# A change to a kernel

A Trainium2 kernel in Tile. Each change is traced through the code before it is run; then its result is given, and at the end why.

## The inputs

From the reference program:

~~~python
D_MODEL = 1024
BATCH = 1
SEQ = 1024
DEPTH = 1
SB_HEADS = 8
SB_HEAD_DIM = 128
SB_WIDTH = SB_HEADS * SB_HEAD_DIM
SB_BLOCK = 128
GDN_HEADS = 8
GDN_HEAD_DIM = 128
GDN_WIDTH = GDN_HEADS * GDN_HEAD_DIM
GDN_CONV = 4
GDN_CHUNK = 64
PEER_HEADS = 8
PEER_N_KEYS = 128
PEER_N_EXPERTS = PEER_N_KEYS * PEER_N_KEYS
PEER_D_KEY = 256
PEER_HALF = PEER_D_KEY // 2
PEER_TOPK = 16
PEER_TOKEN_BLOCK = 128
IN_WIDTH = 3 * SB_WIDTH + 3 * GDN_WIDTH + GDN_WIDTH + 2 * GDN_HEADS + 2 * D_MODEL
EPS = 1e-6
kernel_name = "hybrid_stickbreak_gdn_peer_block"
_drawn_inputs = setup_inputs
def setup_inputs(seed: int = 0) -> dict:
    key = jax.random.key(seed)
    ks = jax.random.split(key, 20)
    f32 = jnp.float32
    nrm = lambda k, shape, scale: jax.random.normal(k, shape, f32) * scale
    gain = lambda k, shape: 1.0 + 0.02 * jax.random.normal(k, shape, f32)
    dt = jnp.exp(jax.random.uniform(ks[7], (DEPTH, GDN_HEADS), f32, np.log(1e-3), np.log(1e-1)))
    return {
        "x": jax.random.normal(ks[0], (BATCH, SEQ, D_MODEL), f32),
        "mix_norm_w": gain(ks[1], (DEPTH, D_MODEL)),
        "w_in": nrm(ks[2], (DEPTH, D_MODEL, IN_WIDTH), D_MODEL ** -0.5),
        "sb_q_norm_w": gain(ks[3], (DEPTH, SB_HEAD_DIM)),
        "sb_k_norm_w": gain(ks[4], (DEPTH, SB_HEAD_DIM)),
        "gdn_conv_w": nrm(ks[5], (DEPTH, GDN_CONV, 3 * GDN_WIDTH), GDN_CONV ** -0.5),
        "gdn_a_log": jnp.log(jax.random.uniform(ks[6], (DEPTH, GDN_HEADS), f32, 1.0, 16.0)),
        "gdn_dt_bias": dt + jnp.log(-jnp.expm1(-dt)),
        "gdn_out_norm_w": gain(ks[8], (DEPTH, GDN_HEAD_DIM)),
        "w_branch_sb": nrm(ks[9], (DEPTH, SB_WIDTH, D_MODEL), SB_WIDTH ** -0.5),
        "w_branch_gdn": nrm(ks[10], (DEPTH, GDN_WIDTH, D_MODEL), GDN_WIDTH ** -0.5),
        "w_out": nrm(ks[11], (DEPTH, D_MODEL, D_MODEL), D_MODEL ** -0.5),
        "ffn_norm_w": gain(ks[12], (DEPTH, D_MODEL)),
        "peer_w_q": nrm(ks[13], (DEPTH, D_MODEL, PEER_HEADS * PEER_D_KEY), D_MODEL ** -0.5),
        "peer_keys1": nrm(ks[14], (DEPTH, PEER_HEADS, PEER_N_KEYS, PEER_HALF), PEER_HALF ** -0.5),
        "peer_keys2": nrm(ks[15], (DEPTH, PEER_HEADS, PEER_N_KEYS, PEER_HALF), PEER_HALF ** -0.5),
        "peer_u": nrm(ks[16], (DEPTH, PEER_N_EXPERTS, D_MODEL), D_MODEL ** -0.5),
        "peer_v": nrm(ks[17], (DEPTH, PEER_N_EXPERTS, D_MODEL), PEER_TOPK ** -0.5),
    }
def setup_inputs(seed=0):
    import zlib
    import numpy as np
    out = dict(_drawn_inputs(seed))
    spreads = {}
    factors = {'mix_norm_w': 2.896,
     'sb_q_norm_w': 7.777,
     'sb_k_norm_w': 7.49,
     'gdn_out_norm_w': 4.96,
     'ffn_norm_w': 24.874}
    for name, (base, spread) in spreads.items():
        noise = np.random.default_rng([zlib.crc32(name.encode()), seed]).standard_normal(out[name].shape)
        drawn = base * np.exp(spread * noise) if base else spread * noise
        out[name] = __import__('jax').numpy.asarray(drawn.astype(out[name].dtype))
    for name, factor in factors.items():
        out[name] = (out[name] * factor).astype(out[name].dtype)
    return out
~~~

## The kernel

This version passes the check below. Parts that the changes do not touch are left out, as marked.

~~~python
from contextlib import ExitStack
import numpy as np
import concourse.bass as bass
import concourse.tile as tile
# ... lines 5 to 10 stand in the diff
OP = mybir.AluOpType
AX = mybir.AxisListType
PSUM = bass.MemoryType.PSUM
DRAM = bass.MemoryType.DRAM
P = 128
D = 1024
S = 1024
H = 8
TH = 512
NTB = TH // P
KD = D // P
CB = 256
EPS = 1e-6
# ... lines 24 to 26 left out
C_BA = 7168
C_GS, C_GG = 7184, 8208
class Block:
    def __init__(self, tc, ins, out):
        self.tc, self.nc, self.i, self.out, self.tok = tc, tc.nc, ins, out, 0
    def acts(self, ins):
        self.tc.stamp_issue_order_token(ins.ins, f"acttab{self.tok}")
    def back_to_exp(self):
        self.acts(self.nc.scalar.preload_act_table_set("natural_log_exp_and_others"))
        self.tok += 1
    def split(self, hi, lo, src, scale=None):
        nc = self.nc
        if scale is None:
            nc.scalar.copy(hi, src)
            nc.vector.tensor_tensor(lo, src, hi.bitcast(F32), op=OP.subtract)
        else:
            nc.scalar.activation(hi, src, AF.Copy, scale=scale)
            nc.vector.scalar_tensor_tensor(lo, src, scale, hi.bitcast(F32), op0=OP.mult, op1=OP.subtract)
    def mm3(self, out, l, r, first, last):
        mm = self.nc.tensor.matmul
        mm(out, l[0], r[0], start=first, stop=False)
        mm(out, l[0], r[1], start=False, stop=False)
        mm(out, l[1], r[0], start=False, stop=last)
    def rsqrt(self, out, x, pool, n):
        nc = self.nc
        a = pool.tile([P, n], F32, name="rs_a")
        nc.scalar.activation(a, x, AF.Ln)
        nc.scalar.activation(a, a, AF.Exp, scale=-0.5)
        b = pool.tile([P, n], F32, name="rs_b")
        nc.vector.tensor_tensor(b, a, a, op=OP.mult)
        nc.vector.tensor_tensor(b, b, x, op=OP.mult)
        nc.vector.tensor_scalar(b, b, -0.5, 1.5, op0=OP.mult, op1=OP.add)
        nc.vector.tensor_tensor(out, a, b, op=OP.mult)
# ... lines 60 to 69 stand in the diff
            self.mm3(out, [a[:, k, j * P:(j + 1) * P] for a in w], [a[:, k] for a in x], k == 0, k == KD - 1)
    def proj_N(self, out, w, x, tb):
        for k in range(KD):
            self.mm3(out, [a[:, k, tb * P:(tb + 1) * P] for a in x], [a[:, k] for a in w], k == 0, k == KD - 1)
    def consts(self, cp, tp):
        nc, i = self.nc, self.i
        jp = tp.tile([P, P], I32, name="jp")
        nc.gpsimd.iota(jp, pattern=[[1, P]], base=0, channel_multiplier=-1)
        self.ident = cp.tile([P, P], F32, name="ident")
# ... lines 79 to 89 stand in the diff
        self.ntri = cp.tile([P, P], F32R, name="ntri")
        nc.vector.tensor_scalar(self.ntri, jp, 0.0, -1.0, op0=OP.is_le, op1=OP.mult)
        self.nones = cp.tile([P, P], F32R, name="nones")
# ... lines 93 to 97 left out
        jj = tp.tile([P, P], I32, name="jj")
        nc.gpsimd.iota(jj, pattern=[[1, P]], base=0, channel_multiplier=0)
# ... lines 100 to 106 stand in the diff
            self.lev.append(m)
        def col(name, src, n):
# ... lines 109 to 115 stand in the diff
        self.gow = col("gow", i["gdn_out_norm_w"].rearrange("o p -> p o"), 1)
        self.convw = cp.tile([P, 4, 24], F32, name="convw")
# ... lines 118 to 127 left out
        self.iota16 = cp.tile([P, 16], F32, name="iota16")
# ... lines 129 to 131 left out
        self.iota128 = cp.tile([P, P], F32, name="iota128")
# ... lines 133 to 135 left out
        self.expert = [cp.tile([P, P], I32, name=f"expert{b}") for b in range(S // P) if b not in self.ef]
        self.state = cp.tile([P, H, P], F32, name="state")
        nc.vector.memset(self.state, 0.0)
        self.halo = cp.tile([P, 24, 3], F32, name="halo")
# ... lines 140 to 192 stand in the diff
        return o
    def sb_v(self, hx, pair):
        w = self.load_w(self.i["w_in"][0], C_V + pair * CB)
        v = self.qkv.tile([P, NTB, CB], F32, name="v")
        for tb in range(NTB):
            if tb % 2 == 0:
                ps2 = self.pmm.tile([P, 2, CB], F32, name="mm")
            self.proj_N(ps2[:, tb % 2], w, hx, tb)
            if tb % 2 == 1:
                self.nc.scalar.copy(v[:, tb - 1:tb + 1], ps2)
        return v
# ... lines 204 to 210 stand in the diff
            diag = rel >= 0
            c0 = rel * P if diag else 0
            d1 = c0 + P if diag else 0
# ... lines 214 to 238 stand in the diff
            mm(po[:, c0:], vs[j], a[:, c0:], start=first, stop=True, skip_group_check=True)
            if not last:
                mm(pc[:, c0:], self.nones, hi[:, c0:], start=first, stop=True, skip_group_check=True)
# ... lines 242 to 245 left out
    def stick_breaking(self, half, hx):
        nc = self.nc
        for pair in range(H // 2):
            k = self.sb_qk(hx, pair, C_K, self.kw, "k")
            q = self.sb_qk(hx, pair, C_Q, self.qw, "q")
            v = self.sb_v(hx, pair)
# ... lines 252 to 280 stand in the diff
        nc.scalar.activation(beta, ps[:, :, 0:H], AF.Exp, scale=-1.0)
        nc.vector.tensor_scalar(beta, beta, 1.0, None, op0=OP.add)
# ... lines 283 to 285 left out
        nc.scalar.activation(e, e, AF.Exp, scale=-1.0)
        nc.scalar.activation(e, e, AF.Ln, bias=1.0)
        nc.vector.scalar_tensor_tensor(a, a, 0.0, e, op0=OP.max, op1=OP.add)
        nc.vector.tensor_tensor(g, a, self.nega[:, None, :].to_broadcast([P, NTB, H]), op=OP.mult)
        ps2 = self.pmm.tile([P, 2, n], F32, name="mm")
        nc.tensor.matmul(ps2[:, 0], self.tri_incl, f(g), start=True, stop=True)
        nc.tensor.matmul(ps2[:, 1], self.ones, f(g), start=True, stop=True)
        G = {"beta": beta}
# ... lines 294 to 301 left out
        nc.vector.tensor_scalar(f(G["neg_eg"]), f(G["eg"]), -1.0, None, op0=OP.mult)
        return G
    def gdn_proj(self, half, hx, pair):
        nc, pool = self.nc, self.sp
        res = [{}, {}]
        for nm, col in (("q", C_GQ), ("k", C_GK), ("v", C_GV), ("z", C_GZ)):
            w = self.load_w(self.i["w_in"][0], col + pair * CB)
# ... lines 309 to 315 stand in the diff
                    blk = "qkv".index(nm) * H + pair * 2 + h
                    x = pool.tile([P, 3 + TH], F32, name="g_x")
# ... lines 318 to 320 left out
                    y0 = pool.tile([P, TH], F32, name="g_y")
# ... lines 322 to 329 left out
    def gdn_head(self, half, head, G, r):
        nc, pool, mm = self.nc, self.sp, self.nc.tensor.matmul
        qT, kT, vT, sz = r["q"], r["k"], r["v"], r["z"]
        f = lambda a: a.rearrange("p a b -> p (a b)")
        tb_sl = lambda a, c: a[:, c * P:(c + 1) * P]
        col = lambda nm, c: G[nm][:, c, head:head + 1]
        W = lambda nm, **kw: self.gw.tile([P, NTB, P], F32, name=nm, **kw)
        pg = lambda: self.pz.tile([P, NTB, P], F32, name="pz")
# ... lines 338 to 344 stand in the diff
        T = lambda nm: pool.tile([P, NTB], F32, name=nm)
        nrm = pool.tile([P, 8], F32, name="g_nrm")
        nc.vector.tensor_scalar(nrm, pn2, EPS, None, op0=OP.add)
        tq, tk = nrm[:, 0:4], nrm[:, 4:8]
        rk, rho, r2, br2, brr = T("g_rk"), T("g_rho"), T("g_r2"), T("g_br2"), None
        self.rsqrt(rk, tk, pool, NTB)
        nc.vector.tensor_tensor(rho, rk, tk, op=OP.mult)
        nc.vector.reciprocal(r2, tk)
        nc.vector.tensor_tensor(br2, r2, G["beta"][:, :, head], op=OP.mult)
# ... lines 354 to 367 stand in the diff
        for c in range(NTB):
            mm(pq[:, c], tb_sl(kT, c), tb_sl(qT, c), start=True, stop=True)
        at = W("g_at")
        nc.vector.tensor_tensor(at, pq, dec, op=OP.mult)
        kn, vn = W("g_kn"), W("g_vn")
# ... lines 373 to 375 left out
        for c in range(NTB):
            nc.scalar.activation(kn[:, c], p1[:, c], AF.Copy, scale=col("wk", c))
        p2 = pg()
        for c in range(NTB):
# ... lines 380 to 396 stand in the diff
            nc.scalar.copy(TN, p4)
# ... lines 398 to 434 stand in the diff
        nc.vector.tensor_scalar(t2, tq, EPS * P, None, op0=OP.mult)
        nc.vector.scalar_tensor_tensor(t2, m, 1.0 / P, t2, op0=OP.mult, op1=OP.add)
        self.rsqrt(fr, t2, pool, NTB)
        nc.vector.tensor_tensor(o, o, fr[:, :, None].to_broadcast([P, NTB, P]), op=OP.mult)
# ... lines 439 to 445 stand in the diff
        nc.sync.dma_start(self.o_gdn[half][head], o2.bitcast(F32))
    def gdn(self, half, hx):
        with self.tc.tile_pool(name="gg", bufs=1) as gg:
            G = self.gdn_gates(half, hx, gg)
            for pair in range(H // 2):
# ... lines 451 to 457 stand in the diff
            for h in range(H):
                for a in range(2):
                    nc.sync.dma_start(o[a][:, h].bitcast(F32), osrc[half][h][:, a])
            for c in range(D // CB):
                wg = self.load_w(self.i["w_in"][0], gcol + c * CB)
                wb = self.load_w(self.i[wname][0], c * CB)
                for j in range(2):
                    k = c * 2 + j
                    pg = self.pmm.tile([P, TH], F32, name="mm")
                    self.proj_T(pg, wg, hx, j)
                    th = pool.tile([P, TH], F32, name="th", bufs=2)
                    self.acts(nc.scalar.activation(th, pg, AF.Sigmoid))
                    pb = self.pmm.tile([P, TH], F32, name="mm")
                    self.proj_T(pb, wb, o, j)
                    nc.vector.tensor_tensor(th, pb, th, op=OP.mult)
                    if br == 0:
                        nc.sync.dma_start(self.part_d[half][k], th)
                    else:
# ... lines 476 to 485 stand in the diff
        for c in range(D // CB):
            w = self.load_w(self.i["w_out"][0], c * CB)
            for tb in range(NTB):
                if tb % 2 == 0:
                    ps2 = self.pmm.tile([P, 2, CB], F32, name="mm")
                self.proj_N(ps2[:, tb % 2], w, mg, tb)
                xa = x2[:, tb, c * CB:(c + 1) * CB]
                nc.vector.tensor_tensor(xa, ps2[:, tb % 2], xa, op=OP.add)
    def keys_T(self, cp):
        nc = self.nc
        self.keysT = cp.tile([P, H, 2, P], F32, name="keysT")
        with self.tc.tile_pool(name="kraw", bufs=1) as kp:
            for t, nm in enumerate(("peer_keys1", "peer_keys2")):
                raw = kp.tile([P, H, P], F32, name="kraw")
                nc.sync.dma_start(raw, self.i[nm][0].rearrange("h n d -> n h d"))
                for h0 in range(0, H, 4):
                    ps = self.pmm.tile([P, 4, P], F32, name="mm")
                    for h in range(4):
                        nc.tensor.transpose(ps[:, h], raw[:, h0 + h], self.ident)
# ... lines 505 to 526 stand in the diff
        nc.vector.match_replace(s, v[:, 0:8], s, -3.0e38)
        nc.vector.max(v[:, 8:16], s)
        nc.vector.max_index(ix[:, 8:16], v[:, 8:16], s)
# ... lines 530 to 537 stand in the diff
            for t in range(2):
                ps = self.pmm.tile([P, TH], F32, name="mm")
                self.proj_T(ps, w, hx, t)
                qt = pool.tile([P, TH], F32, name="r_q", bufs=3)
                nc.scalar.copy(qt, ps)
                q.append(qt)
            for tb in range(0, NTB, 2):
                ps = self.pz.tile([P, 2, 2, P], F32, name="pz")
                for u in range(2):
                    for t in range(2):
                        mm(ps[:, u, t], q[t][:, (tb + u) * P:(tb + u + 1) * P], self.keysT[:, h, t],
                           start=True, stop=True)
                s = pool.tile([P, 2, 2, P], F32, name="r_s", bufs=2)
# ... lines 551 to 565 stand in the diff
        nc.vector.tensor_tensor(cand[:, :, 64:112].rearrange("p h (i j) -> p h i j", j=4),
                                v[:, 0, :, 4:16, None].to_broadcast([P, H, 12, 4]),
                                v[:, 1, :, None, 0:4].to_broadcast([P, H, 12, 4]), op=OP.add)
# ... lines 569 to 575 stand in the diff
        gs = pool.tile([P, H], F32, name="r_gs")
        nc.vector.tensor_reduce(gs, g, axis=AX.X, op=OP.add)
        nc.vector.reciprocal(gs, gs)
        nc.vector.tensor_tensor(g, g, gs[:, :, None].to_broadcast(B3), op=OP.mult)
        T = lambda nm, dt=F32: pool.tile(B3, dt, name=nm)
        a, b = T("r_a", U32), T("r_b", U32)
        fa, fb, big, fi = T("r_fa"), T("r_fb"), T("r_big"), [T("r_i"), T("r_j")]
        nc.vector.tensor_scalar(big, c, 64.0, None, op0=OP.is_ge)
        for t, (o1, s1, o2, s2, off) in enumerate(((OP.logical_shift_right, 4, OP.logical_shift_right, 2, -12.0),
# ... lines 585 to 589 left out
            nc.vector.scalar_tensor_tensor(fb, fb, off, fa, op0=OP.add, op1=OP.subtract)
            nc.vector.tensor_tensor(fb, fb, big, op=OP.mult)
# ... lines 592 to 606 stand in the diff
                nc.vector.tensor_copy(self.ef[blk][t].rearrange("p (h k) -> p h k", k=K), e[t])
        if blk in self.ef:
# ... lines 609 to 612 left out
    def gate_table(self, blks, pool):
        nc, mm = self.nc, self.nc.tensor.matmul
        for n, blk in enumerate(blks):
            ps = self.pz.tile([P, 3, P], F32, name="pz")
            for a, src in enumerate((*self.ef[blk], self.gate[blk])):
# ... lines 618 to 631 stand in the diff
                        mm(pg[:, u], o2, o1, start=True, stop=True)
                    nc.scalar.copy(stg[:, :, t1 - t0:t1 - t0 + 4], pg.rearrange("p t e -> p e t"))
                c0 = n * P + t0
                nc.sync.dma_start(self.g_d[:, :, c0:c0 + 64].rearrange("a e t -> e a t"), stg)
    def dense(self, hx, blks, G):
        nc, mm = self.nc, self.nc.tensor.matmul
        nb = len(blks)
        W = nb * P
# ... lines 640 to 642 left out
        with ExitStack() as ctx:
# ... lines 644 to 650 left out
                    ps = self.pz.tile([P, 4, P], F32, name="pz")
# ... lines 652 to 654 left out
                ps = self.pmm.tile([P, W], F32, name="mm")
# ... lines 656 to 661 left out
            with self.tc.tile_pool(name="gt", bufs=1) as gt:
# ... lines 663 to 667 left out
            for g0 in range(0, NE1, G):
                A, Vs = [], []
                for e1 in range(g0, g0 + G):
# ... lines 671 to 677 left out
                    raw = vp.tile([P, D], F32, name="v_raw")
                    nc.sync.dma_start(raw, V[e1 * P:(e1 + 1) * P, :])
                    v2 = [vp.tile([P, D], F32R, name=f"d_v{a}", bufs=G + 1) for a in range(2)]
                    self.split(v2[0], v2[1], raw)
# ... lines 682 to 688 stand in the diff
                                     q == 0, q == G - 1)
                        nc.vector.tensor_tensor(acc[:, n, sl], ps, acc[:, n, sl], op=OP.add)
            for n, blk in enumerate(blks):
                nc.sync.dma_start(self.out[0, blk * P:(blk + 1) * P, :], acc[:, n])
    def gather_block(self, blk):
        nc = self.nc
        n = H * 16
        h2 = self.gp.tile([P, D], F32, name="gb_h2", bufs=1)
        nc.sync.dma_start(h2, self.h2_d[blk])
        acc = self.gp.tile([P, D], F32, name="gb_acc", bufs=1)
        nc.sync.dma_start(acc, self.x2_d[blk])
        act = self.gp.tile([P, n], F32, name="gb_act", bufs=2)
        ix = self.expert[blk]
        def rows(tab, p):
            r = self.gp.tile([P, D], F32, name="gb_row", bufs=4)
            nc.gpsimd.indirect_dma_start(out=r, out_offset=None, in_=self.i[tab][0],
                                         in_offset=bass.IndirectOffsetOnAxis(ap=ix[:, p:p + 1], axis=0))
# ... lines 706 to 715 left out
        t0 = blk * P
        nc.sync.dma_start(self.out[0, t0:t0 + P, :], acc)
    def half(self, half, hp, x2_in):
        nc, tc = self.nc, self.tc
        new_h = lambda: [hp.tile([P, KD, TH], F32R, name=f"h{a}") for a in range(2)]
        hx = new_h()
        if x2_in is None:
            with tc.tile_pool(name="nin", bufs=1) as nin:
                self.norm_in(half, hx, nin)
            with tc.tile_pool(name="sp", bufs=2) as self.sp, tc.tile_pool(name="qkv", bufs=2) as self.qkv:
                self.stick_breaking(half, hx)
# ... lines 727 to 750 stand in the diff
    with ExitStack() as ctx:
        pool = lambda *a, **k: ctx.enter_context(tc.tile_pool(*a, **k))
        b.acts(nc.scalar.preload_act_table_set("natural_log_exp_and_others"))
        dr = pool(name="dram", bufs=1, space=DRAM)
        b.o_sb = [[dr.tile([P, 2, TH], F32, name=f"osb{a}_{h}") for h in range(H)] for a in range(2)]
# ... lines 756 to 780 stand in the diff
            b.gather_block(blk)
_INS = ("x", "mix_norm_w", "w_in", "sb_q_norm_w", "sb_k_norm_w", "gdn_conv_w", "gdn_a_log", "gdn_dt_bias",
# ... lines 783 to 788 left out
    arrays, ins = {}, {}
# ... lines 790 to 792 left out
        ins[name] = nc.dram_tensor(name, a.shape, mybir.dt.from_np(a.dtype), kind="ExternalInput").ap()
# ... lines 794 to 797 left out
~~~

## The check

Each version is built for the chip and then run in the instruction-level simulator with its race detector on. The run must end, and the outputs must be finite and agree with the reference within bounds. A version can fail by a data race, a semaphore race, a deadlock, NaN or inf, wrong values, a read of memory that it has not written, or a refusal by the build. The simulator fills memory that was never written with NaN and refuses most reads of bytes that still belong to an earlier tile. Tile gives a tile its slot at its first write; tiles of one tag take their slots in the order in which the code first writes them, while other ready work may be reordered; a deadlock over slots is found when the kernel is built.

## Change 1, to the kernel above

~~~diff
--- before.py
+++ after.py
@@ -5,6 +5,7 @@
 from concourse import mybir
 F32 = mybir.dt.float32
 F32R = mybir.dt.float32r
+BF16 = mybir.dt.bfloat16
 I32 = mybir.dt.int32
 U32 = mybir.dt.uint32
 AF = mybir.ActivationFunctionType
@@ -60,10 +61,10 @@
     def load_w(self, src, c0, n=CB):
         hi = self.wp.tile([P, KD, n], F32R, name="w_hi")
         lo = self.wp.tile([P, KD, n], F32R, name="w_lo")
-        for k0 in range(0, KD, 4):
-            raw = self.wraw.tile([P, 4, n], F32, name="w_raw")
-            self.nc.sync.dma_start(raw, src[k0 * P:(k0 + 4) * P, c0:c0 + n].rearrange("(k p) n -> p k n", p=P))
-            self.split(hi[:, k0:k0 + 4], lo[:, k0:k0 + 4], raw)
+        for k0 in range(0, KD, 2):
+            raw = self.wraw.tile([P, 2, n], F32, name="w_raw")
+            self.nc.sync.dma_start(raw, src[k0 * P:(k0 + 2) * P, c0:c0 + n].rearrange("(k p) n -> p k n", p=P))
+            self.split(hi[:, k0:k0 + 2], lo[:, k0:k0 + 2], raw)
         return hi, lo
     def proj_T(self, out, w, x, j):
         for k in range(KD):
@@ -79,11 +80,11 @@
         nc.vector.tensor_scalar(self.ident, jp, 0.0, None, op0=OP.is_equal)
         self.identr = cp.tile([P, P], F32R, name="identr")
         nc.vector.tensor_scalar(self.identr, jp, 0.0, None, op0=OP.is_equal)
-        self.strict = cp.tile([P, P], F32, name="strict")
+        self.strict = cp.tile([P, P], BF16, name="strict")
         nc.vector.tensor_scalar(self.strict, jp, 0.0, None, op0=OP.is_gt)
         self.tri_incl = cp.tile([P, P], F32, name="tri_incl")
         nc.vector.tensor_scalar(self.tri_incl, jp, 0.0, None, op0=OP.is_ge)
-        self.neg_excl = cp.tile([P, P], F32, name="neg_excl")
+        self.neg_excl = cp.tile([P, P], BF16, name="neg_excl")
         nc.vector.tensor_scalar(self.neg_excl, jp, 0.0, NEG, op0=OP.is_lt, op1=OP.mult)
         self.negr_strict = cp.tile([P, P], F32R, name="negr_strict")
         nc.vector.tensor_scalar(self.negr_strict, jp, 0.0, NEG, op0=OP.is_le, op1=OP.mult)
@@ -100,7 +101,7 @@
         nc.vector.tensor_tensor(pp, pp, jj, op=OP.bitwise_xor)
         self.lev = []
         for l in range(7):
-            m = cp.tile([P, P], F32, name=f"lev{l}")
+            m = cp.tile([P, P], BF16, name=f"lev{l}")
             nc.vector.tensor_single_scalar(jj, pp, l, op=OP.logical_shift_right)
             nc.vector.tensor_scalar(m, jj, 1.0, -1.0, op0=OP.is_equal, op1=OP.mult)
             nc.vector.tensor_tensor(m, m, self.strict, op=OP.mult)
@@ -109,7 +110,6 @@
             t = cp.tile([P, n], F32, name=name)
             nc.sync.dma_start(t, src)
             return t
-        self.mixw = col("mixw", i["mix_norm_w"].rearrange("o (k p) -> p (o k)", p=P), KD)
         self.qw = col("qw", i["sb_q_norm_w"].rearrange("o p -> p o"), 1)
         nc.vector.tensor_scalar(self.qw, self.qw, float(P) ** -0.5, None, op0=OP.mult)
         self.kw = col("kw", i["sb_k_norm_w"].rearrange("o p -> p o"), 1)
@@ -140,53 +140,38 @@
         nc.vector.memset(self.halo, 0.0)
     def norm_in(self, half, hx, pool):
         nc = self.nc
-        xs = pool.tile([P, NTB, D], F32, name="xin")
-        ss = pool.tile([P, NTB], F32, name="ss")
-        sq = pool.tile([P, D], F32, name="sq")
+        wrow = pool.tile([P, D], F32, name="mixw")
+        nc.sync.dma_start(wrow, self.i["mix_norm_w"].to_broadcast([P, D]))
         for tb in range(NTB):
             t0 = half * TH + tb * P
-            nc.sync.dma_start(xs[:, tb], self.i["x"][0, t0:t0 + P, :])
-            nc.scalar.activation(sq, xs[:, tb], AF.Square, accum_out=ss[:, tb:tb + 1])
-        nc.vector.tensor_scalar(ss, ss, 1.0 / D, EPS, op0=OP.mult, op1=OP.add)
-        r = pool.tile([P, NTB], F32, name="r")
-        self.rsqrt(r, ss, pool, NTB)
-        for tb in range(NTB):
-            nc.vector.tensor_scalar(xs[:, tb], xs[:, tb], r[:, tb:tb + 1], None, op0=OP.mult)
-        self.to_T(hx, xs, self.mixw)
-    def to_T(self, hx, xs, w):
-        nc = self.nc
-        for k in range(KD):
-            ps = self.pmm.tile([P, NTB, P], F32, name="mm")
-            for tb in range(NTB):
-                nc.tensor.transpose(ps[:, tb], xs[:, tb, k * P:(k + 1) * P], self.ident)
-            self.split(hx[0][:, k], hx[1][:, k], ps.rearrange("p a b -> p (a b)"),
-                       None if w is None else w[:, k:k + 1])
+            x = pool.tile([P, D], F32, name="xin", bufs=2)
+            nc.sync.dma_start(x, self.i["x"][0, t0:t0 + P, :])
+            self.norm_T(hx, x, wrow, tb, pool)
     def sb_qk(self, hx, pair, col, wcol, name):
         nc, pool = self.nc, self.sp
         w = self.load_w(self.i["w_in"][0], col + pair * CB)
         ss = pool.tile([P, NTB, 2], F32, name="qk_ss")
         junk = pool.tile([P, P], F32, name="qk_junk")
         nat = pool.tile([P, 2, NTB, P], F32, name="qk_nat")
-        pss = []
         for tb in range(NTB):
             if tb % 2 == 0:
-                ps2 = self.pmm.tile([P, 2, CB], F32, name="mm")
-            ps = ps2[:, tb % 2]
-            self.proj_N(ps, w, hx, tb)
+                ps2 = self.pmm.tile([P, 2, 2, P], F32, name="mm")
+            self.proj_N(ps2[:, tb % 2].rearrange("p h d -> p (h d)"), w, hx, tb)
+            if tb % 2 == 1:
+                nc.scalar.copy(nat[:, :, tb - 1:tb + 1].rearrange("p h t d -> p t h d"), ps2)
+        for tb in range(NTB):
             for h in range(2):
-                nc.scalar.activation(junk, ps[:, h * P:(h + 1) * P], AF.Square, accum_out=ss[:, tb, h:h + 1])
-            pss.append(ps)
+                nc.scalar.activation(junk, nat[:, h, tb], AF.Square, accum_out=ss[:, tb, h:h + 1])
         ssf = ss.rearrange("p a b -> p (a b)")
         nc.vector.tensor_scalar(ssf, ssf, 1.0 / P, EPS, op0=OP.mult, op1=OP.add)
         r = pool.tile([P, NTB, 2], F32, name="qk_r")
         self.rsqrt(r.rearrange("p a b -> p (a b)"), ssf, pool, NTB * 2)
         for tb in range(NTB):
             for h in range(2):
-                nc.scalar.activation(nat[:, h, tb], pss[tb][:, h * P:(h + 1) * P], AF.Copy,
-                                     scale=r[:, tb, h:h + 1])
+                nc.scalar.activation(nat[:, h, tb], nat[:, h, tb], AF.Copy, scale=r[:, tb, h:h + 1])
         o = self.qkv.tile([P, 2, TH], F32, name=name)
         for h in range(2):
-            ps = self.pmm.tile([P, NTB, P], F32, name="mm")
+            ps = self.pz.tile([P, NTB, P], F32, name="pz")
             for tb in range(NTB):
                 nc.tensor.transpose(ps[:, tb], nat[:, h, tb], self.ident)
             nc.scalar.activation(o[:, h], ps.rearrange("p a b -> p (a b)"), AF.Copy, scale=wcol)
@@ -204,7 +189,7 @@
     def sb_attend(self, half, head, q, kts, vs):
         nc, pool, mm = self.nc, self.sp, self.nc.tensor.matmul
         nb = len(kts)
-        po = self.po.tile([P, TH], F32, name="po")
+        po = self.pc.tile([P, TH], F32, name="pc")
         pc = self.pc.tile([P, TH], F32, name="pc")
         for j in reversed(range(nb)):
             rel = j - (nb - NTB)
@@ -214,25 +199,25 @@
             first, last = j == nb - 1, j == 0
             pz = self.pz.tile([P, TH], F32, name="pz")
             mm(pz[:, c0:], kts[j], q[:, c0:], start=True, stop=True)
-            t = pool.tile([P, TH], F32, name="sb_t")
+            t = pool.tile([P, TH], F32, name="sb_t", bufs=3)
             nc.scalar.activation(t[:, c0:], pz[:, c0:], AF.Abs)
             nc.scalar.activation(t[:, c0:], t[:, c0:], AF.Exp, scale=-1.0)
             nc.scalar.activation(t[:, c0:], t[:, c0:], AF.Ln, bias=1.0)
             nc.vector.scalar_tensor_tensor(t[:, c0:], pz[:, c0:], 0.0, t[:, c0:], op0=OP.max, op1=OP.add)
             if diag:
                 nc.vector.tensor_tensor(t[:, c0:d1], t[:, c0:d1], self.strict, op=OP.mult)
-            hi = pool.tile([P, TH], F32R, name="sb_hi")
-            lo = pool.tile([P, TH], F32R, name="sb_lo")
+            hi = pool.tile([P, TH], F32R, name="sb_hi", bufs=3)
+            lo = pool.tile([P, TH], F32R, name="sb_lo", bufs=3)
             self.split(hi[:, c0:], lo[:, c0:], t[:, c0:])
             mm(pz[:, c0:], self.ntri, hi[:, c0:], start=False, stop=True, skip_group_check=True)
             mm(pz[:, c0:], self.ntri, lo[:, c0:], start=False, stop=True, skip_group_check=True)
             if diag:
                 mm(pz[:, c0:d1], self.identr, self.negr_strict, start=False, stop=True, skip_group_check=True)
-            a = pool.tile([P, TH], F32, name="sb_a")
+            a = pool.tile([P, TH], F32, name="sb_a", bufs=3)
             if diag:
                 nc.scalar.activation(a[:, c0:d1], pz[:, c0:d1], AF.Exp)
             if d1 < TH:
-                cs = pool.tile([P, TH], F32, name="sb_c")
+                cs = pool.tile([P, TH], F32, name="sb_c", bufs=3)
                 nc.scalar.copy(cs[:, d1:], pc[:, d1:])
                 nc.vector.tensor_tensor(cs[:, d1:], pz[:, d1:], cs[:, d1:], op=OP.add)
                 nc.scalar.activation(a[:, d1:], cs[:, d1:], AF.Exp)
@@ -252,29 +237,24 @@
             if half == 0:
                 nc.sync.dma_start(self.k_old[pair], k)
                 nc.sync.dma_start(self.v_old[pair], v)
-            else:
-                ko = self.qkv.tile([P, 2, TH], F32, name="ko")
-                nc.sync.dma_start(ko, self.k_old[pair])
-                vo = self.qkv.tile([P, NTB, CB], F32, name="vo")
-                nc.sync.dma_start(vo, self.v_old[pair])
             for h in range(2):
                 kts = [k[:, h, j * P:(j + 1) * P] for j in range(NTB)]
                 vs = [v[:, j, h * P:(h + 1) * P] for j in range(NTB)]
                 if half:
-                    kts = [ko[:, h, j * P:(j + 1) * P] for j in range(NTB)] + kts
-                    vs = [vo[:, j, h * P:(h + 1) * P] for j in range(NTB)] + vs
+                    ko = self.qkv.tile([P, TH], F32, name="ko")
+                    nc.sync.dma_start(ko, self.k_old[pair][:, h])
+                    vo = self.qkv.tile([P, NTB, P], F32, name="vo")
+                    nc.sync.dma_start(vo, self.v_old[pair][:, :, h * P:(h + 1) * P])
+                    kts = [ko[:, j * P:(j + 1) * P] for j in range(NTB)] + kts
+                    vs = [vo[:, j] for j in range(NTB)] + vs
                 self.sb_attend(half, pair * 2 + h, q[:, h], kts, vs)
     def gdn_gates(self, half, hx, pool):
         nc = self.nc
         n = NTB * H
-        hi = pool.tile([P, KD, 16], F32R, name="ba_hi")
-        lo = pool.tile([P, KD, 16], F32R, name="ba_lo")
-        raw = pool.tile([P, KD, 16], F32, name="ba_raw")
-        nc.sync.dma_start(raw, self.i["w_in"][0][:, C_BA:C_BA + 16].rearrange("(k p) n -> p k n", p=P))
-        self.split(hi, lo, raw)
+        w = self.load_w(self.i["w_in"][0], C_BA, 16)
         ps = self.pmm.tile([P, NTB, 16], F32, name="mm")
         for tb in range(NTB):
-            self.proj_N(ps[:, tb], (hi, lo), hx, tb)
+            self.proj_N(ps[:, tb], w, hx, tb)
         t = lambda nm: pool.tile([P, NTB, H], F32, name=nm)
         f = lambda a: a.rearrange("p a b -> p (a b)")
         a, e, beta, g = t("g_a"), t("g_e"), t("g_beta"), t("g_g")
@@ -309,7 +289,7 @@
             for h in range(2):
                 ps = self.pmm.tile([P, TH], F32, name="mm")
                 self.proj_T(ps, w, hx, h)
-                y = self.qkv.tile([P, TH], F32, name=f"g{nm}", bufs=3)
+                y = self.qkv.tile([P, TH], F32, name=f"g{nm}", bufs=2 if nm == "v" else 4)
                 if nm == "z":
                     self.acts(nc.scalar.activation(y, ps, AF.Silu))
                 else:
@@ -338,7 +318,7 @@
         pn = pg()
         pn2 = f(pn)[:, 0:8]
         for a, src in enumerate((qT, kT)):
-            sq = pool.tile([P, TH], F32, name="g_sq", bufs=1)
+            sq = pool.tile([P, TH], F32, name="g_y")
             nc.scalar.activation(sq, src, AF.Square)
             for c in range(NTB):
                 mm(pn2[:, a * 4 + c:a * 4 + c + 1], tb_sl(sq, c), self.ones[:, 0:1], start=True, stop=True)
@@ -354,14 +334,14 @@
         px = pg()
         for c in range(NTB):
             mm(px[:, c], col("gc", c).to_broadcast([P, P]), self.ident, start=True, stop=True)
-        dec = W("g_dec", bufs=1)
+        dec = W("g_dec")
         nc.vector.tensor_tensor(dec, px, self.neg_excl[:, None, :].to_broadcast([P, NTB, P]), op=OP.add)
         for c in range(NTB):
             nc.scalar.activation(dec[:, c], dec[:, c], AF.Exp, bias=col("ngc", c))
         pk = pg()
         for c in range(NTB):
             mm(pk[:, c], tb_sl(kT, c), tb_sl(kT, c), start=True, stop=True)
-        MT = W("g_MT", bufs=1)
+        MT = W("g_MT")
         for c in range(NTB):
             nc.vector.scalar_tensor_tensor(MT[:, c], pk[:, c], br2[:, c:c + 1], dec[:, c], op0=OP.mult, op1=OP.mult)
         pq = pg()
@@ -380,17 +360,17 @@
             nc.tensor.transpose(p2[:, c], tb_sl(vT, c), self.ident)
         for c in range(NTB):
             nc.scalar.activation(vn[:, c], p2[:, c], AF.Copy, scale=rho[:, c:c + 1])
-        M = W("g_M", bufs=1)
+        M = W("g_M")
         p3 = pg()
         for c in range(NTB):
             nc.tensor.transpose(p3[:, c], MT[:, c], self.ident)
         nc.scalar.copy(M, p3)
         lev = lambda l: self.lev[l][:, None, :].to_broadcast([P, NTB, P])
-        X, TT, TN = W("g_X", bufs=1), W("g_TT"), None
+        X, TT = MT, W("g_TT")
         nc.vector.tensor_tensor(X, MT, lev(0), op=OP.mult)
         nc.vector.tensor_tensor(TT, X, self.ident[:, None, :].to_broadcast([P, NTB, P]), op=OP.add)
+        TN = W("g_TN")
         for l in range(1, 7):
-            TN = W("g_TN", bufs=1)
             p4 = pg()
             for c in range(NTB):
                 nc.tensor.transpose(p4[:, c], TT[:, c], self.ident)
@@ -398,37 +378,32 @@
             p5 = pg()
             for c in range(NTB):
                 mm(p5[:, c], M[:, c], TT[:, c], start=True, stop=True)
-            X = W("g_X", bufs=1)
             nc.vector.tensor_tensor(X, p5, lev(l), op=OP.mult)
             p6 = pg()
             for c in range(NTB):
                 mm(p6[:, c], TN[:, c], X[:, c], start=True, stop=True)
-            T2 = W("g_TT")
-            nc.vector.tensor_tensor(T2, p6, TT, op=OP.add)
-            TT = T2
+            nc.vector.tensor_tensor(TT, p6, TT, op=OP.add)
         St = self.state[:, head]
-        o = W("g_o", bufs=1)
-        for c in range(NTB):
-            ps = self.ps.tile([P, P], F32, name="ps")
-            mm(ps, tb_sl(kT, c), St, start=True, stop=True)
+        o = dec
+        for c in range(NTB):
+            ps = self.pc.tile([P, 2, P], F32, name="pc")
+            mm(ps[:, 0], tb_sl(kT, c), St, start=True, stop=True)
+            mm(ps[:, 1], tb_sl(qT, c), St, start=True, stop=True)
             R = pool.tile([P, P], F32, name="g_R")
-            nc.vector.scalar_tensor_tensor(R, ps, col("neg_eg", c), vn[:, c], op0=OP.mult, op1=OP.add)
-            ps1 = self.ps.tile([P, P], F32, name="ps")
-            mm(ps1, tb_sl(qT, c), St, start=True, stop=True)
+            nc.vector.scalar_tensor_tensor(R, ps[:, 0], col("neg_eg", c), vn[:, c], op0=OP.mult, op1=OP.add)
             o1 = pool.tile([P, P], F32, name="g_o1")
-            nc.scalar.activation(o1, ps1, AF.Copy, scale=col("eg", c))
-            ps2 = self.ps.tile([P, P], F32, name="ps")
-            mm(ps2, TT[:, c], R, start=True, stop=True)
+            nc.scalar.activation(o1, ps[:, 1], AF.Copy, scale=col("eg", c))
+            ps = self.pc.tile([P, P], F32, name="pc")
+            mm(ps, TT[:, c], R, start=True, stop=True)
             u = pool.tile([P, P], F32, name="g_u")
-            nc.scalar.activation(u, ps2, AF.Copy, scale=br2[:, c:c + 1])
-            ps3 = self.ps.tile([P, P], F32, name="ps")
-            mm(ps3, kn[:, c], u, start=True, stop=True)
-            nc.vector.scalar_tensor_tensor(St, St, col("egl", c), ps3, op0=OP.mult, op1=OP.add)
-            ps4 = self.ps.tile([P, P], F32, name="ps")
-            mm(ps4, at[:, c], u, start=True, stop=True)
-            nc.vector.tensor_tensor(o[:, c], ps4, o1, op=OP.add)
+            nc.scalar.activation(u, ps, AF.Copy, scale=br2[:, c:c + 1])
+            ps = self.pc.tile([P, 2, P], F32, name="pc")
+            mm(ps[:, 0], kn[:, c], u, start=True, stop=True)
+            mm(ps[:, 1], at[:, c], u, start=True, stop=True)
+            nc.vector.scalar_tensor_tensor(St, St, col("egl", c), ps[:, 0], op0=OP.mult, op1=OP.add)
+            nc.vector.tensor_tensor(o[:, c], ps[:, 1], o1, op=OP.add)
         m = T("g_m")
-        jk = pool.tile([P, P], F32, name="g_jk")
+        jk = pool.tile([P, P], F32, name="g_o1")
         for c in range(NTB):
             nc.scalar.activation(jk, o[:, c], AF.Square, accum_out=m[:, c:c + 1])
         t2, fr = T("g_t2"), T("g_fr")
@@ -439,7 +414,7 @@
         p7 = pg()
         for c in range(NTB):
             nc.tensor.transpose(p7[:, c], o[:, c], self.ident)
-        ot = pool.tile([P, TH], F32, name="g_ot", bufs=1)
+        ot = sz
         nc.vector.scalar_tensor_tensor(ot, f(p7), self.gow, sz, op0=OP.mult, op1=OP.mult)
         o2 = pool.tile([P, 2, TH], F32R, name="g_o2", bufs=1)
         self.split(o2[:, 0], o2[:, 1], ot)
@@ -451,7 +426,7 @@
                 r = self.gdn_proj(half, hx, pair)
                 for h in range(2):
                     self.gdn_head(half, pair * 2 + h, G, r[h])
-    def merge(self, half, hx, mg, pool):
+    def merge(self, half, hx, pool):
         nc = self.nc
         for br, (osrc, wname, gcol) in enumerate(((self.o_sb, "w_branch_sb", C_GS), (self.o_gdn, "w_branch_gdn", C_GG))):
             o = [pool.tile([P, KD, TH], F32R, name=f"o{a}") for a in range(2)]
@@ -476,10 +451,16 @@
                         pt = pool.tile([P, TH], F32, name="part", bufs=2)
                         nc.sync.dma_start(pt, self.part_d[half][k])
                         nc.vector.tensor_tensor(th, th, pt, op=OP.add)
-                        self.split(mg[0][:, k], mg[1][:, k], th)
+                        m2 = pool.tile([P, 2, TH], F32R, name="m2", bufs=2)
+                        self.split(m2[:, 0], m2[:, 1], th)
+                        nc.sync.dma_start(self.mg_d[half][k], m2.bitcast(F32))
             self.back_to_exp()
-    def out_proj(self, half, mg, x2):
-        nc = self.nc
+    def out_proj(self, half, x2, pool):
+        nc = self.nc
+        mg = [pool.tile([P, KD, TH], F32R, name=f"mg{a}") for a in range(2)]
+        for k in range(KD):
+            for a in range(2):
+                nc.sync.dma_start(mg[a][:, k].bitcast(F32), self.mg_d[half][k][:, a])
         for tb in range(NTB):
             t0 = half * TH + tb * P
             nc.sync.dma_start(x2[:, tb], self.i["x"][0, t0:t0 + P, :])
@@ -505,22 +486,28 @@
                     nc.scalar.copy(self.keysT[:, h0:h0 + 4, t], ps)
     def ffn_norm(self, half, x2, hx, pool):
         nc = self.nc
-        h2 = pool.tile([P, NTB, D], F32, name="h2")
         wrow = pool.tile([P, D], F32, name="ffnw")
         nc.sync.dma_start(wrow, self.i["ffn_norm_w"].to_broadcast([P, D]))
-        ss = pool.tile([P, NTB], F32, name="f_ss")
-        r = pool.tile([P, NTB], F32, name="f_r")
         for tb in range(NTB):
-            nc.scalar.activation(h2[:, tb], x2[:, tb], AF.Square, accum_out=ss[:, tb:tb + 1])
+            h2 = self.norm_T(hx, x2[:, tb], wrow, tb, pool)
+            nc.sync.dma_start(self.h2_d[half * NTB + tb], h2)
+            nc.sync.dma_start(self.x2_d[half * NTB + tb], x2[:, tb])
+    def norm_T(self, hx, x, wrow, tb, pool):
+        nc = self.nc
+        h = pool.tile([P, D], F32, name="n_h", bufs=2)
+        ss = pool.tile([P, 1], F32, name="n_ss", bufs=2)
+        nc.scalar.activation(h, x, AF.Square, accum_out=ss)
         nc.vector.tensor_scalar(ss, ss, 1.0 / D, EPS, op0=OP.mult, op1=OP.add)
-        self.rsqrt(r, ss, pool, NTB)
-        for tb in range(NTB):
-            nc.vector.scalar_tensor_tensor(h2[:, tb], x2[:, tb], r[:, tb:tb + 1], wrow,
-                                           op0=OP.mult, op1=OP.mult)
-            nc.sync.dma_start(self.h2_d[half * NTB + tb], h2[:, tb])
-            nc.sync.dma_start(self.x2_d[half * NTB + tb], x2[:, tb])
-        self.to_T(hx, h2, None)
-    def top16(self, v, ix, s, pool):
+        r = pool.tile([P, 1], F32, name="n_r", bufs=2)
+        self.rsqrt(r, ss, pool, 1)
+        nc.vector.scalar_tensor_tensor(h, x, r, wrow, op0=OP.mult, op1=OP.mult)
+        for k0 in range(0, KD, 4):
+            ps = self.pz.tile([P, 4, P], F32, name="pz")
+            for k in range(4):
+                nc.tensor.transpose(ps[:, k], h[:, (k0 + k) * P:(k0 + k + 1) * P], self.ident)
+            self.split(*[a[:, k0:k0 + 4, tb * P:(tb + 1) * P] for a in hx], ps)
+        return h
+    def top16(self, v, ix, s):
         nc = self.nc
         nc.vector.max(v[:, 0:8], s)
         nc.vector.max_index(ix[:, 0:8], v[:, 0:8], s)
@@ -530,8 +517,8 @@
     def route(self, half, hx, pool):
         nc, mm = self.nc, self.nc.tensor.matmul
         K = 16
-        v = pool.tile([P, NTB, 2, H, K], F32, name="r_v")
-        ix = pool.tile([P, NTB, 2, H, K], U32, name="r_ix")
+        v = [self.rb.tile([P, 2, H, K], F32, name="r_v", bufs=4) for _ in range(NTB)]
+        ix = [self.rb.tile([P, 2, H, K], U32, name="r_ix", bufs=4) for _ in range(NTB)]
         for h in range(H):
             w = self.load_w(self.i["peer_w_q"][0], h * CB)
             q = []
@@ -551,15 +538,15 @@
                 nc.scalar.copy(s, ps)
                 for u in range(2):
                     for t in range(2):
-                        self.top16(v[:, tb + u, t, h], ix[:, tb + u, t, h], s[:, u, t], pool)
-        for tb in range(NTB):
-            self.route_block(half, tb, v[:, tb], ix[:, tb], pool)
-    def route_block(self, half, tb, v, ix, pool):
+                        self.top16(v[tb + u][:, t, h], ix[tb + u][:, t, h], s[:, u, t])
+        return [lambda tb=tb: self.route_block(half, tb, v[tb], ix[tb]) for tb in range(NTB)]
+    def route_block(self, half, tb, v, ix):
         nc = self.nc
         K = 16
         blk = half * NTB + tb
         B3 = [P, H, K]
-        cand = pool.tile([P, H, 112], F32, name="r_cand", bufs=2)
+        pool = self.rb
+        cand = self.gp.tile([P, H, P], F32, name="gb_row", bufs=4)[:, :, 0:112]
         nc.vector.tensor_tensor(cand[:, :, 0:64].rearrange("p h (i j) -> p h i j", j=16),
                                 v[:, 0, :, 0:4, None].to_broadcast([P, H, 4, 16]),
                                 v[:, 1, :, None, :].to_broadcast([P, H, 4, 16]), op=OP.add)
@@ -569,7 +556,7 @@
         cv = pool.tile(B3, F32, name="r_cv")
         c = pool.tile(B3, U32, name="r_c")
         for h in range(H):
-            self.top16(cv[:, h], c[:, h], cand[:, h], pool)
+            self.top16(cv[:, h], c[:, h], cand[:, h])
         g = self.gate[blk].rearrange("p (h k) -> p h k", k=K)
         nc.vector.tensor_tensor(g, cv, cv[:, :, 0:1].to_broadcast(B3), op=OP.subtract)
         nc.scalar.activation(g, g, AF.Exp)
@@ -592,15 +579,18 @@
             nc.vector.tensor_tensor(fi[t], fa, fb, op=OP.add)
         ixf = pool.tile([P, 2, H, K], F32, name="r_ixf")
         nc.vector.tensor_copy(ixf, ix)
-        B4 = [P, H, K, K]
+        HH = H // 2
+        B4 = [P, HH, K, K]
         e = []
         for t in range(2):
-            oh = pool.tile(B4, F32, name="r_oh")
-            nc.vector.tensor_tensor(oh, fi[t][:, :, :, None].to_broadcast(B4),
-                                    self.iota16[:, None, None, :].to_broadcast(B4), op=OP.is_equal)
-            nc.vector.tensor_tensor(oh, oh, ixf[:, t, :, None, :].to_broadcast(B4), op=OP.mult)
             et = T(f"r_e{t}")
-            nc.vector.tensor_reduce(et, oh, axis=AX.X, op=OP.add)
+            for h0 in (0, HH):
+                hs = slice(h0, h0 + HH)
+                oh = self.gp.tile([P, D], F32, name="gb_row", bufs=4).rearrange("p (h k j) -> p h k j", h=HH, k=K)
+                nc.vector.tensor_tensor(oh, fi[t][:, hs, :, None].to_broadcast(B4),
+                                        self.iota16[:, None, None, :].to_broadcast(B4), op=OP.is_equal)
+                nc.vector.tensor_tensor(oh, oh, ixf[:, t, hs, None, :].to_broadcast(B4), op=OP.mult)
+                nc.vector.tensor_reduce(et[:, hs], oh, axis=AX.X, op=OP.add)
             e.append(et)
         for t in range(2):
             if blk in self.ef:
@@ -618,14 +608,20 @@
                 nc.tensor.transpose(ps[:, a], src, self.ident)
             tr = pool.tile([P, 3, P], F32, name="gt_tr", bufs=2)
             nc.scalar.copy(tr, ps)
+            ne2 = pool.tile([P, P], F32, name="gt_ne2", bufs=2)
+            nc.vector.tensor_scalar(ne2, tr[:, 1], -1.0, None, op0=OP.mult)
             for t0 in range(0, P, 64):
                 stg = pool.tile([P, P, 64], F32, name="gt_stg", bufs=2)
                 for t1 in range(t0, t0 + 64, 4):
-                    pg = self.pc.tile([P, 4, P], F32, name="pc") if t1 % 8 else self.po.tile([P, 4, P], F32, name="po")
+                    pg = self.pc.tile([P, 4, P], F32, name="pc")
                     for u in range(4):
                         t = t1 + u
-                        o2 = pool.tile([P, P], F32, name="gt_o2", bufs=4)
-                        nc.vector.tensor_scalar(o2, self.iota128, tr[:, 1, t:t + 1], None, op0=OP.is_equal)
+                        o2 = pool.tile([P, P], F32, name="gt_o2", bufs=6)
+                        if t % 2:
+                            nc.gpsimd.tensor_scalar(o2, self.iota128, tr[:, 1, t:t + 1], None, op0=OP.is_equal)
+                        else:
+                            nc.scalar.activation(o2, self.iota128, AF.Abs, bias=ne2[:, t:t + 1])
+                            nc.scalar.activation(o2, o2, AF.Relu, scale=-1.0, bias=1.0)
                         o1 = pool.tile([P, P], F32, name="gt_o1", bufs=4)
                         nc.vector.tensor_scalar(o1, self.iota128, tr[:, 0, t:t + 1], tr[:, 2, t:t + 1],
                                                 op0=OP.is_equal, op1=OP.mult)
@@ -682,7 +678,7 @@
                     Vs.append(v2)
                 for n in range(nb):
                     for dh in range(2):
-                        ps = self.ps.tile([P, 512], F32, name="ps")
+                        ps = self.pc.tile([P, 512], F32, name="pc")
                         sl = slice(dh * 512, dh * 512 + 512)
                         for q in range(G):
                             self.mm3(ps, [a[:, n * P:(n + 1) * P] for a in A[q]], [a[:, sl] for a in Vs[q]],
@@ -727,24 +723,22 @@
             with tc.tile_pool(name="sp", bufs=2) as self.sp, tc.tile_pool(name="qkv", bufs=2) as self.qkv, \
                     tc.tile_pool(name="gw", bufs=2) as self.gw:
                 self.gdn(half, hx)
-        with tc.tile_pool(name="mg", bufs=1) as mgp:
+        if x2_in is None:
+            with tc.tile_pool(name="mo", bufs=1) as mo:
+                self.merge(half, hx, mo)
+        with tc.tile_pool(name="fn", bufs=1) as fn:
+            x2 = fn.tile([P, NTB, D], F32, name="x2")
             if x2_in is None:
-                mg = [mgp.tile([P, KD, TH], F32R, name=f"mg{a}") for a in range(2)]
-                with tc.tile_pool(name="mo", bufs=1) as mo:
-                    self.merge(half, hx, mg, mo)
-            with tc.tile_pool(name="fn", bufs=1) as fn:
-                x2 = fn.tile([P, NTB, D], F32, name="x2")
-                if x2_in is None:
-                    self.out_proj(half, mg, x2)
-                else:
-                    nc.sync.dma_start(x2, x2_in[0, half * TH:(half + 1) * TH].rearrange("(a p) d -> p a d", p=P))
-                hx = new_h()
-                self.ffn_norm(half, x2, hx, fn)
+                self.out_proj(half, x2, fn)
+            else:
+                nc.sync.dma_start(x2, x2_in[0, half * TH:(half + 1) * TH].rearrange("(a p) d -> p a d", p=P))
+            hx = new_h()
+            self.ffn_norm(half, x2, hx, fn)
         with tc.tile_pool(name="rt", bufs=1) as rt:
             self.keys_T(rt)
-            self.route(half, hx, rt)
-        return hx
-def block_kernel(tc, ins, out, x2_in=None, nd=4, G=4):
+            blocks = self.route(half, hx, rt)
+        return hx, blocks
+def block_kernel(tc, ins, out, x2_in=None, nd=3, G=4):
     b = Block(tc, ins, out)
     b.dense_blks = list(range(S // P - nd, S // P))
     nc = tc.nc
@@ -756,25 +750,30 @@
         b.o_gdn = [[dr.tile([P, 2, TH], F32, name=f"ogd{a}_{h}") for h in range(H)] for a in range(2)]
         b.k_old = [dr.tile([P, 2, TH], F32, name=f"kold{h}") for h in range(H // 2)]
         b.v_old = [dr.tile([P, NTB, CB], F32, name=f"vold{h}") for h in range(H // 2)]
+        b.mg_d = [[dr.tile([P, 2, TH], F32, name=f"mgd{a}_{h}") for h in range(KD)] for a in range(2)]
         b.part_d = [[dr.tile([P, TH], F32, name=f"part{a}_{h}") for h in range(KD)] for a in range(2)]
         b.g_d = dr.tile([P, P, TH], F32, name="g_d")
         b.h2_d = [dr.tile([P, D], F32, name=f"h2d{a}") for a in range(S // P)]
         b.x2_d = [dr.tile([P, D], F32, name=f"x2d{a}") for a in range(S // P)]
         cp = pool(name="consts", bufs=1)
         b.pmm = pool(name="pmm", bufs=2, space=PSUM)
-        b.pz = pool(name="pz", bufs=2, space=PSUM)
-        b.pc = pool(name="pc", bufs=1, space=PSUM)
-        b.po = pool(name="po", bufs=1, space=PSUM)
-        b.ps = pool(name="ps", bufs=2, space=PSUM)
+        b.pz = pool(name="pz", bufs=4, space=PSUM)
+        b.pc = pool(name="pc", bufs=2, space=PSUM)
         with tc.tile_pool(name="ctmp", bufs=1) as tp:
             b.consts(cp, tp)
         b.gp = pool(name="gp", bufs=1)
+        b.rb = pool(name="rb", bufs=1)
         hp = pool(name="hp", bufs=1)
         with ExitStack() as wctx:
-            b.wraw = wctx.enter_context(tc.tile_pool(name="wraw", bufs=2))
+            b.wraw = wctx.enter_context(tc.tile_pool(name="wraw", bufs=3))
             b.wp = wctx.enter_context(tc.tile_pool(name="wp", bufs=2))
-            for half in range(2):
-                hx = b.half(half, hp, x2_in)
+            hx, late = b.half(0, hp, x2_in)
+            late.pop(0)()
+            hx, blocks = b.half(1, hp, x2_in)
+            for f in reversed(blocks):
+                f()
+            for f in late:
+                f()
         if nd:
             b.dense(hx, b.dense_blks, G)
         for blk in range(S // P - nd):
~~~

### Trace

1. The hunks, in the diff's order.
 - Imports: BF16 added.
 - `load_w`: `w_raw` becomes [P,2,n], four trips of two k, and `wraw` gets bufs=3.
 - `consts`: `strict`, `neg_excl` and `lev*` become BF16. `mixw` leaves `cp`.
 - `norm_in` and `ffn_norm`: both go through the new `norm_T`, with tags n_h, n_ss, n_r and PSUM tag `pz`.
 - `sb_qk`: PSUM is copied to `nat` first, then squared and scaled there. Transposes move to `pz`.
 - `sb_attend`: `po` moves to tag `pc`. Four tags get bufs=3.
 - `stick_breaking`: `ko`, `vo` are loaded per head.
 - `gdn_gates`: uses `load_w` with n=16.
 - `gdn_proj` and `gdn_head`: new buf counts. `X = MT`, `o = dec`, `ot = sz`, TT is updated in place, and PSUM `ps` becomes `pc`.
 - `merge` and `out_proj`: `mg` travels through DRAM `mg_d`.
 - `route`: `v`, `ix` become four tiles each in `rb` with bufs=4, and closures are returned.
 - `route_block`: scratch in `rb` (bufs=1); `cand` and `oh` in `gp` tag gb_row (bufs=4).
 - `gate_table`: one-hots move to GpSimd and ScalarE.
 - `dense`: uses `pc`.
 - `block_kernel`: nd=3, PSUM pools 2+4+2, and blocks called late.

2. PSUM space: `pmm` 2, `pz` 4, `pc` 2 gives 8 tiles, each of one 2 KiB bank or less (4·128·4 = 2048 B). The skill's PSUM page gives 8 banks per partition. This fits exactly.

3. `load_w`: k0 = 0, 2, 4, 6 writes hi and lo slices 0:2 up to 6:8, so all eight k are written. With n=16 the same loop covers C_BA, and `proj_N` reads a[:, k] of width 16 into ps[:, tb] of width 16. It agrees.

4. BF16 masks: are the values kept? `strict` is 0/1 and `lev` is 0/-1, both exact in bf16. `neg_excl` is NEG, left out; as an additive mask before Exp a slightly rounded large negative number still yields zero. They are VectorE operands in SBUF, never matmul operands, in the lines shown.

5. `norm_T`: h holds Square output, then is overwritten by `scalar_tensor_tensor` before the transposes read it. For k0 = 0 and 4, `a[:, k0:k0+4, tb*P:(tb+1)*P]` is [P,4,P], matching ps. Over tb = 0..3 every column of hx is written. `wrow` comes from `mix_norm_w` of shape (1,1024) broadcast to [P,D], which is the form used for ffn_norm_w.

6. `sb_qk`: at tb=1, `nat[:, :, 0:2]` is viewed as p t h d against ps2 [P,2,2,P]; at tb=3 slices 2:4. All of nat is written before Square reads it.

7. Can `po` and `pc` of one tag block each other? Two slots, and both tiles live through one head. The first write of the first j is `po`, then `pc`; j=3 gives c0=384, d1=512=TH, so `pc` is not read before it is written. The next head's `po` waits for the release of an earlier tile of the tag, whose readers precede it in the code. No cycle.

8. `gdn_head`: does `X = MT` spoil anything? MT is transposed into p3 and M copied before `tensor_tensor(X, MT, lev(0))`, and Tile tracks the write after read. `dec` is last read for `at`, before `o[:, c]` is written. The `pc` tag per chunk has three tiles on two slots, each consumed before its successor but one is needed: ps[:,0] and ps[:,1] feed R and o1, then the second feeds u. Each release depends only on earlier code. It holds.

9. `merge`: m2 goes to `mg_d[half][k]`, and `out_proj` reads `mg_d[half][k][:, a]`, for k = 0..7. Same names, written first.

10. `gate_table`: `ne2` is written from tr[:,1] before the bias reads it. Relu(1 - |iota - e|) is 1 or 0 for integers. GpSimd's operands are SBUF tiles, and PSUM is not touched. Fine.

11. Now the lifetimes of `r_v`. `v = [self.rb.tile([P, 2, H, K], F32, name="r_v", bufs=4) for _ in range(NTB)]`: four tiles per half on four slots, eight tiles over the kernel. Half 0's `route` writes A0..A3 at h=0 and fills all four slots. `hx, late = b.half(0, ...)` then `late.pop(0)()` runs A0's block, the last reader of A0. One slot comes free. A1, A2, A3 are still to be read by the remaining closures.

12. `b.half(1, ...)` then writes B0..B3 in `route`, at h=0. With tb=0, u=0 the first `top16(v[0][:, 0, 0], ...)` gives B0 A0's slot. With u=1, B1 needs a slot. What frees one? Tile releases a slot after all the accessors of its tile. A1 is read in `late[0]`, A2 and A3 after it, and the driver calls these after `for f in reversed(blocks): f()`. So B1 must wait for a late block.

13. Could the scheduler simply bring the late block forward, since A1 is ready long before? Its first write is `cand = self.gp.tile(..., name="gb_row", bufs=4)`, and its later scratch is `r_cv`, `r_c`, `r_a` in `rb` at bufs=1. Tiles of one tag are first written in code order. B3's block comes first in `reversed(blocks)`, so its `gb_row` cand and its `r_cv` precede A1's. B3's cand reads `v[:, 0, ...]` and `v[:, 1, ...]` of B3, filled over all h by half 1's `route`, and B3 is itself after B1 in the tag's order.

14. The cycle: B1's first write waits for the release of A1; A1's last read waits for late block 1's cand; this waits its turn behind B3's block; B3's block waits for B3's values, behind B1. `r_ix` has the same count of four and the same cycle, through the scratch. Seven live tiles are asked of four slots. No line of `route` or `block_kernel` breaks it: only A0 is popped early.

15. Remaining place: SBUF totals cannot be formed because lines are left out, though the route pool loses r_oh and r_cand while `rb` gains 8 KiB for r_v and r_ix. `late` closures do not read hx, so `hp` rotation is untouched.

16. The one finding is the slot cycle over `r_v`/`r_ix`, with seven live tiles against bufs=4. It is independent of timing and would be met when Tile builds the schedule, before any simulated value. A space refusal is the only visible rival and nothing printed establishes one. The forecast is a deadlock.

Verdict before the run: it deadlocks (chance of passing: 5 in 100).

### Result

The version deadlocked.

~~~text
DeadlockException: Deadlock detected!
Tile gb_h2_34390 (needed by I-34391, InstDMACopy from kernel.py::693) is waiting for a slot of tag 'gb_h2' (without tag= or offset=, a tile's tag is its name) of pool 'gp' (bufs=1); all of that tag's slots are held by gb_h2_33101.
Tile gb_acc_34392 (needed by I-34393, InstDMACopy from kernel.py::695) is waiting for a slot of tag 'gb_acc' (without tag= or offset=, a tile's tag is its name) of pool 'gp' (bufs=1); all of that tag's slots are held by gb_acc_33103.
Tile r_v_18947 (needed by I-19043, InstMax from kernel.py::512) is waiting for a slot of tag 'r_v' (without tag= or offset=, a tile's tag is its name) of pool 'rb' (bufs=4); all of that tag's slots are held by r_v_18946, r_v_8710, r_v_8711, r_v_8712.
Tile r_s_19157 (needed by I-19158, InstTensorCopy from kernel.py::538) is waiting for a slot of tag 'r_s' (without tag= or offset=, a tile's tag is its name) of pool 'rt' (bufs=2); all of that tag's slots are held by r_s_19031, r_s_19058.
Tile pz_19404 (needed by I-19405, InstMatmult from kernel.py::535) is waiting for a slot of tag 'pz' (without tag= or offset=, a tile's tag is its name) of pool 'pz' (bufs=4); all of that tag's slots are held by pz_19152, pz_19179, pz_19278, pz_19305.
Tile r_q_19528 (needed by I-19529, InstTensorCopy from kernel.py::529) is waiting for a slot of tag 'r_q' (without tag= or offset=, a tile's tag is its name) of pool 'rt' (bufs=3); all of that tag's slots are held by r_q_19375, r_q_19402, r_q_19501.
Tile w_hi_19836 (needed by I-19840, InstTensorCopy from kernel.py::41) is waiting for a slot of tag 'w_hi' (without tag= or offset=, a tile's tag is its name) of pool 'wp' (bufs=2); all of that tag's slots are held by w_hi_19584, w_hi_19710.
Tile mm_19629 (needed by I-19630, InstMatmult from kernel.py::48) is waiting for a slot of tag 'mm' (without tag= or offset=, a tile's tag is its name) of pool 'pmm' (bufs=2); all of that tag's slots are held by mm_19503, mm_19602.
[cut]
~~~

## Trying a fix

Step 14 already found it: r_v_18947 is its B1, r_v_18946 B0, and r_v_8710 to r_v_8712 are A1 to A3; the message is cut. The repair must read A1 to A3 before half 1's `route`; earlier calls also cure `r_ix` without more SBUF.

~~~diff
--- before.py
+++ after.py
@@ -769,9 +769,8 @@
             b.wp = wctx.enter_context(tc.tile_pool(name="wp", bufs=2))
             hx, late = b.half(0, hp, x2_in)
-            late.pop(0)()
+            for f in late:
+                f()
             hx, blocks = b.half(1, hp, x2_in)
             for f in reversed(blocks):
-                f()
-            for f in late:
                 f()
         if nd:
~~~

All four readers of half 0's `r_v` and `r_ix` now precede half 1's first writes in the code, so four slots suffice and each release depends on earlier work only. Scratch and `gb_row` follow the same order, and no SBUF is added, whereas seven slots would cost 6 KiB more per partition. The remaining risk is a fault hidden by the deadlock, such as a wrong value; nothing printed points to one. Chance of passing: 85 in 100.

The patched version passed the check.

The run confirms that four slots suffice once half 0's four blocks precede half 1; it was not run on a chip. This cures the fault and leaves the new pools and the closures in place. It gives up calling three blocks after half 1's `route`. The try was too strict in saying that the repair must read A1 to A3 before half 1's `route`: seven slots each for `r_v` and `r_ix` would keep the order of the change and meet the count of live tiles; whether the extra 6 KiB per partition fits was not tried.

## Why change 1 failed

The case turns on the stated Tile rule that tiles of one tag are first written in code order, joined to a slot's release only after the last reader of its tile. Ready work cannot step past a tile of its own tag that is still waiting.

Before the change, `route` held one `r_v` and one `r_ix` per half in pool `rt`, and called `route_block` for every `tb` before it returned. All readers of half 0's values therefore stood ahead of half 1's first write.

On a chip. The build stops while the instructions are being ordered, so no program exists and nothing reaches a chip.

The trace in hindsight. Steps 11 to 14 decided it. Step 1 is wrong in two details on which the verdict does not rest: the diff gives bufs=3 to five `sb_attend` tags (`sb_t`, `sb_hi`, `sb_lo`, `sb_a`, `sb_c`), not four, and in `gate_table` only `o2` moves to GpSimd and ScalarE, while `o1` stays on `nc.vector`.

Step 4 rested on a left-out value of NEG, and step 15 left the SBUF total open. The failing run simulated nothing; the pass of the patched version, which keeps those lines, shows no wrong value and no space refusal there. The `r_ix` half of step 14 does not appear in the printed part of the message, and no run tested it alone.

To carry over. When the last readers of tiles are moved behind a later phase, by closures or otherwise, count the live tiles of each tag against its bufs, and check that the other tiles which those readers need are not first written, in code order, behind work that waits for the slots those readers would free.
